# A change to a kernel

A Trainium2 kernel in raw Bass. Each change is traced through the code before it is run; then its result is given, and at the end why.

## The inputs

From the reference program:

~~~python
D_MODEL = 1024
BATCH = 1
SEQ = 512
DEPTH = 2
HEAD_DIM = 64
NSA_HEADS = 8
NSA_KV_GROUPS = 2
NSA_HPG = NSA_HEADS // NSA_KV_GROUPS
CMP_LEN = 32
CMP_STRIDE = 16
CMP_HIDDEN = 256
SEL_BLOCK = 64
SEL_TOPK = 16
WINDOW = 512
NSA_QBLOCK = 64
FORCE_BONUS = 1e4
GLA_HEADS = 4
GLA_DK = 32
GLA_DV = 64
GLA_RANK = 16
GLA_TAU = 16.0
GLA_CHUNK = 64
SG_GROUPS = 4
SG_CH = 64
SG_CHUNK = 128
NSA_W = NSA_HEADS * HEAD_DIM
GLA_W = GLA_HEADS * GLA_DV
SG_W = SG_GROUPS * SG_CH
D_MIX = NSA_W + GLA_W + SG_W
KV_W = NSA_KV_GROUPS * HEAD_DIM
IN_SIZES = (NSA_W, KV_W, KV_W, KV_W, KV_W, KV_W, KV_W, NSA_HEADS * 3,
            GLA_HEADS * GLA_DK, GLA_HEADS * GLA_DK, GLA_W, GLA_RANK, GLA_W, 2 * SG_W)
D_IN = sum(IN_SIZES)
D_FF = -(-8 * D_MODEL // (3 * 256)) * 256
ROPE_THETA = 10000.0
NORM_EPS = 1e-6
DEPTH_2 = 1
GRID_W = 64
CTX_LEN = 256
Q_BLOCK = 128
DIFF_HEADS = 4
DIFF_V_DIM = 2 * HEAD_DIM
DIFF_WIDTH = DIFF_HEADS * DIFF_V_DIM
GQA_Q_HEADS = 8
GQA_KV_HEADS = 2
def setup_inputs(seed=0):
    out = dict(first_inputs(seed))
    for name, value in second_inputs(seed + 1).items():
        if name != "x":
            out[name + "_2"] = value
    return out
def setup_inputs(seed=0):
    import zlib
    import numpy as np
    out = dict(_drawn_inputs(seed))
    spreads = {}
    factors = {'attn_norm': 4.719,
     'cmp_pos_k': 8.0,
     'cmp_pos_v': 3.573,
     'gla_b_up': 5.949,
     'gla_norm': 8.0,
     'sg_ln_g': 8.0,
     'sg_ln_b': 8.0,
     'ffn_norm': 4.953,
     'final_norm': 2.759,
     'b_mod_2': 6.382,
     'norm1_g_2': 8.0,
     'norm2_g_2': 8.0,
     'diff_lq1_2': 8.0,
     'diff_lk1_2': 8.0,
     'diff_lq2_2': 5.757,
     'diff_lk2_2': 3.771,
     'diff_subln_g_2': 8.0,
     'gqa_q_norm_g_2': 8.0,
     'gqa_k_norm_g_2': 8.0,
     'peer_wq_2': 3.835,
     'peer_subkeys_2': 3.808,
     'peer_u_2': 4.279,
     'peer_v_2': 3.805,
     'final_norm_g_2': 2.838}
    for name, (base, spread) in spreads.items():
        noise = np.random.default_rng([zlib.crc32(name.encode()), seed]).standard_normal(out[name].shape)
        drawn = base * np.exp(spread * noise) if base else spread * noise
        out[name] = __import__('jax').numpy.asarray(drawn.astype(out[name].dtype))
    for name, factor in factors.items():
        out[name] = (out[name] * factor).astype(out[name].dtype)
    return out
~~~

## The kernel

This version passes the check below. Parts that the changes do not touch are left out, as marked.

~~~python
import itertools
from contextlib import ExitStack
import numpy as np
import concourse.bass as bass
from concourse import mybir
F32 = mybir.dt.float32
BF16 = mybir.dt.bfloat16
U32 = mybir.dt.uint32
ALU = mybir.AluOpType
ACT = mybir.ActivationFunctionType
AX_X = mybir.AxisListType.X
P = 128
D = 1024
KT = D // P
S = 512
ST = S // P
CTX = 256
HD = 64
# ... lines 19 to 25 left out
Z_Q, Z_KC, Z_VC, Z_KS, Z_KW, Z_GQ, Z_GK, Z_GR, Z_U = 0, 512, 640, 768, 896, 1024, 1152, 1280, 1536
# ... lines 27 to 39 left out
def psum(nc, shape, dt):
    return nc.psum_tensor(f"psum{next(NAMES)}", shape, dt)
class Sems:
    def __init__(self, nc, ctx):
        self.nc, self.ctx = nc, ctx
    def one(self, name, credit=0):
        handle = self.ctx.enter_context(self.nc.semaphore(f"{name}_{next(NAMES)}"))
        self.ctx.callback(self.nc.gpsimd.sem_clear, handle)
        if credit:
            self.nc.gpsimd.sem_inc(handle, credit)
        return handle
    def two(self, name, credit=0):
        return [self.one(name + "0", credit), self.one(name + "1", credit)]
def wait_apart(eng, sem, value, passed):
    eng.wait_ge(sem, value)
    eng.sem_inc(passed, 1)
def paired(eng, n, body):
    if n // 2:
        with eng.Fori(0, n // 2) as p:
# ... lines 59 to 62 left out
def load_all(nc, moves):
    with ExitStack() as ctx:
        landed = Sems(nc, ctx).one("copies_landed")
# ... lines 66 to 71 left out
def rmsnorm(nc, C, src, gain, dst, n=S, shift=None, kt=KT, store=None):
    with ExitStack() as ctx:
        sem = Sems(nc, ctx)
        squares = ctx.enter_context(sbuf(nc, [P, kt, S], F32))
        root = ctx.enter_context(sbuf(nc, [P, S], F32))
        inv = ctx.enter_context(sbuf(nc, [P, S], F32))
        total = ctx.enter_context(psum(nc, [P, S], F32))
        squared, summed, rooted, inverted, scaled, done, stored = [
            sem.one(x) for x in ("squared", "summed", "rooted", "inverted", "scaled", "norm_done", "norm_stored")]
        block = ctx.enter_context(nc.Block())
        @block.scalar
        def _(act):
            for k in range(kt):
                nc.scalar.activation(squares[:, k, :n], src[:, k, :n], ACT.Square).then_inc(squared, 1)
            act.wait_ge(summed, 1)
            nc.scalar.activation(root[:, :n], total[:, :n], ACT.Sqrt, bias=C.eps[:, 0:1],
                                 scale=1.0 / (kt * P)).then_inc(rooted, 1)
        @block.tensor
        def _(pe):
            for k in range(kt):
                pe.wait_ge(squared, k + 1)
                mm = nc.tensor.matmul(total[:, :n], C.ones[:, :], squares[:, k, :n], start=(k == 0), stop=(k == kt - 1))
            mm.then_inc(summed, 1)
        @block.vector
        def _(dve):
            dve.wait_ge(rooted, 1)
            nc.vector.reciprocal(inv[:, :n], root[:, :n]).then_inc(inverted, 1)
            dve.wait_ge(inverted, 1)
            for k in range(kt):
                op = nc.vector.scalar_tensor_tensor(dst[:, k, :n], src[:, k, :n], gain[:, k:k + 1], inv[:, :n],
# ... lines 102 to 108 left out
        def _(sp):
            if store is not None:
                for k in range(kt):
                    sp.wait_ge(done if shift is not None else scaled, k + 1)
                    sp.dma_start(store[k * P:(k + 1) * P, :], dst[:, k, :n]).then_inc(stored, 16)
                sp.wait_ge(stored, 16 * kt)
def project(nc, C, weight, n, rhs, cols, dst):
    with ExitStack() as ctx:
        sem = Sems(nc, ctx)
        w = ctx.enter_context(sbuf(nc, [P, 2, KT * P], F32))
        out = ctx.enter_context(sbuf(nc, [P, 2, cols], F32))
        acc = ctx.enter_context(psum(nc, [P, 2, S], F32))
        w_landed = sem.two("w_landed")
        mm_done, evacuated, stored = sem.two("mm_done", 1), sem.two("evacuated", 1), sem.two("stored", 16)
# ... lines 123 to 150 left out
def project_tokens(nc, C, weight, width, tiles, lhs, dst):
    with ExitStack() as ctx:
        sem = Sems(nc, ctx)
        w = ctx.enter_context(sbuf(nc, [P, KT, width], F32))
        out = ctx.enter_context(sbuf(nc, [P, tiles, width], F32))
        acc = ctx.enter_context(psum(nc, [P, 2, 2 * S], F32))
        w_landed, mm_done, evacuated, stored = [sem.one(x) for x in ("w_landed", "mm_done", "evacuated", "stored")]
# ... lines 158 to 185 left out
def project_add(nc, C, weight, kt, rhs, x, gate=None):
    with ExitStack() as ctx:
        sem = Sems(nc, ctx)
        w = ctx.enter_context(sbuf(nc, [P, 2, kt * P], F32))
        acc = ctx.enter_context(psum(nc, [P, 2, S], F32))
        w_landed, mm_done, added = sem.two("w_landed"), sem.two("mm_done", 1), sem.two("added", 1)
# ... lines 192 to 199 left out
        def _(pe):
            def body(p, s):
                pe.wait_ge(added[s], p + 1)
                pe.wait_ge(w_landed[s], 16 * p + 16)
                for k in range(kt):
                    mm = nc.tensor.matmul(acc[:, s, :], w[:, s, k * P:(k + 1) * P], rhs(k),
                                          start=(k == 0), stop=(k == kt - 1))
# ... lines 207 to 216 left out
def ffn_up(nc, C, weight, h, a):
    with ExitStack() as ctx:
        sem = Sems(nc, ctx)
        w = ctx.enter_context(sbuf(nc, [P, 4, KT * P], F32))
        sig = ctx.enter_context(sbuf(nc, [P, 2, S], F32))
        acc = ctx.enter_context(psum(nc, [P, 4, S], F32))
        w_landed, gated = sem.two("w_landed"), sem.two("gated")
        mm_done, product = sem.two("mm_done", 1), sem.two("product", 1)
# ... lines 225 to 244 left out
        def _(act):
            def body(p, s):
                act.wait_ge(product[s], p + 1)
                act.wait_ge(mm_done[s], 2 * p + 2)
                nc.scalar.activation(sig[:, s, :], acc[:, 2 * s, :], ACT.Silu).then_inc(gated[s], 1)
            paired(act, FT, body)
        @block.vector
        def _(dve):
            def body(p, s):
                dve.wait_ge(gated[s], p + 1)
# ... lines 255 to 258 left out
def rope(nc, C, src, dst, n, cos, sin, rot, cols=S, col0=0, head_gain=None):
    with ExitStack() as ctx:
        sem = Sems(nc, ctx)
        z, zn, sq, a, b, out = [ctx.enter_context(sbuf(nc, [P, 2, cols], F32)) for _ in range(6)]
        turned = ctx.enter_context(psum(nc, [P, 2, S], F32))
        total = ctx.enter_context(psum(nc, [P, 2, S], F32))
        landed, squared, summed, rooted, turn_done, cos_done = [
            sem.two(x) for x in ("z_landed", "squared", "sq_summed", "rooted", "turned", "cos_done")]
        inverted, normed, sin_done, summed2 = [sem.two(x, 1) for x in ("inverted", "normed", "sin_done", "roped")]
        stored = sem.two("stored", 16)
        block = ctx.enter_context(nc.Block())
        x = zn if head_gain is not None else z
        ready, unit, first = (normed, 1, 2) if head_gain is not None else (landed, 16, 16)
        last = summed2 if cos is not None else normed
        fin = out if cos is not None else zn
        @block.sync
        def _(sp):
            def body(p, s):
                sp.wait_ge(last[s], p + 1)
                sp.dma_start(z[:, s, :], src[bass.ds((2 * p + s) * P, P), :]).then_inc(landed[s], 16)
            paired(sp, n, body)
        @block.tensor
        def _(pe):
            def body(p, s):
                if head_gain is not None:
                    pe.wait_ge(inverted[s], p + 1)
                    pe.wait_ge(squared[s], p + 1)
                    nc.tensor.matmul(total[:, s, :cols], C.ones64[:, :], sq[:, s, :],
                                     start=True, stop=True).then_inc(summed[s], 1)
                if cos is not None:
                    pe.wait_ge(sin_done[s], p + 1)
                    pe.wait_ge(ready[s], unit * p + first)
                    nc.tensor.matmul(turned[:, s, :cols], rot[:, :], x[:, s, :],
                                     start=True, stop=True).then_inc(turn_done[s], 1)
            paired(pe, n, body)
        @block.scalar
        def _(act):
            def body(p, s):
                if head_gain is not None:
                    act.wait_ge(landed[s], 16 * (p + 1))
                    nc.scalar.activation(sq[:, s, :], z[:, s, :], ACT.Square).then_inc(squared[s], 1)
                    act.wait_ge(summed[s], p + 1)
                    nc.scalar.activation(a[:, s, :], total[:, s, :cols], ACT.Sqrt, bias=C.eps[:, 0:1],
                                         scale=1.0 / HD).then_inc(rooted[s], 1)
                act.wait_ge(last[s], p + 2)
                act.dma_start(dst[bass.ds((2 * p + s) * P, P), col0:col0 + cols], fin[:, s, :]).then_inc(stored[s], 16)
            paired(act, n, body)
            for s in range(min(2, n)):
                act.wait_ge(stored[s], 16 * ((n + 1 - s) // 2) + 16)
        @block.vector
        def _(dve):
            def body(p, s):
                if head_gain is not None:
                    dve.wait_ge(rooted[s], p + 1)
                    nc.vector.reciprocal(b[:, s, :], a[:, s, :]).then_inc(inverted[s], 1)
                    dve.wait_ge(inverted[s], p + 2)
                    if cos is None:
                        dve.wait_ge(stored[s], 16 * p + 16)
                    nc.vector.scalar_tensor_tensor(zn[:, s, :], z[:, s, :], head_gain, b[:, s, :], ALU.mult,
                                                   ALU.mult).then_inc(normed[s], 1)
                    dve.wait_ge(normed[s], p + 2)
                else:
                    dve.wait_ge(landed[s], 16 * (p + 1))
                if cos is not None:
                    nc.vector.tensor_tensor(a[:, s, :], x[:, s, :], cos[:, :], ALU.mult).then_inc(cos_done[s], 1)
                    dve.wait_ge(turn_done[s], p + 1)
                    nc.vector.tensor_tensor(b[:, s, :], turned[:, s, :cols], sin[:, :], ALU.mult).then_inc(sin_done[s], 1)
                    dve.wait_ge(cos_done[s], p + 1)
                    dve.wait_ge(sin_done[s], p + 2)
                    dve.wait_ge(stored[s], 16 * p + 16)
                    nc.vector.tensor_tensor(out[:, s, :], a[:, s, :], b[:, s, :], ALU.add).then_inc(summed2[s], 1)
            paired(dve, n, body)
def attention(nc, C, steps, q_src, k_src, v_src, keys, causal, dv, dst, gate=None, acc=None,
              first=False, own_mask=None):
    kt = (keys + P - 1) // P
    kw = [min(P, keys - j * P) for j in range(kt)]
    q0 = [j * P if causal else 0 for j in range(kt)]
    with ExitStack() as ctx:
        sem = Sems(nc, ctx)
        sb = lambda shape: ctx.enter_context(sbuf(nc, shape, F32))
        q = sb([HD + 1, 4, S])
        k = sb([HD + 1, 4, kt * P])
        v = sb([P, 4, kt, P])
        gates = sb([P, 4, S])
        prob = sb([P, 2, kt, S])
# ... lines 344 to 352 stand in the diff
            "diag_made", "row_made", "row_placed", "pv_done", "max_read", "exp_read")]
# ... lines 354 to 374 stand in the diff
                for s in range(4):
                    body(p, s, s % 2, 2 * p + s // 2)
        @block.sync
        def _(sp):
            def body(p, s, w, m):
                sp.wait_ge(out_made[w], m + 1)
                sp.dma_start(q[0:HD, s, :], q_src(p, s)).then_inc(landed[s], 16)
                sp.dma_start(k[0:HD, s, 0:keys], k_src(p, s)).then_inc(landed[s], 16)
                if keys % P:
                    sp.dma_start(v[0:keys, s, 0, 0:dv], v_src(p, s)).then_inc(landed[s], 16)
                else:
                    sp.dma_start(v[:, s, :, 0:dv], v_src(p, s)).then_inc(landed[s], 16)
                if gate is not None:
                    sp.dma_start(gates[0:HD, s, :], gate(p, s)).then_inc(landed[s], 16)
            in_turn(sp, body)
        @block.tensor
        def _(pe):
            def raw_scores(p, s, w, m):
                pe.wait_ge(landed[s], 16 * loads * p + 16 * loads)
# ... lines 394 to 414 stand in the diff
                pe.wait_ge(ones_set, 1 if wide else 2)
                for j in range(kt):
                    pe.wait_ge(exp_read[j % 2], head * ((kt + 1 - j % 2) // 2) + j // 2 + 1)
                    mm = nc.tensor.matmul(shifted[0:kw[j], j % 2, q0[j]:S], k[:, s, j * P:j * P + kw[j]],
                                          q[:, s, q0[j]:S], start=True, stop=True)
                    if causal:
                        mm = nc.tensor.matmul(shifted[:, j % 2, q0[j]:q0[j] + P], C.ident_b[:, :], C.mask_k[:, :],
                                              start=False, stop=True, skip_group_check=True)
                    if own_mask is not None:
                        mm = nc.tensor.matmul(shifted[0:keys, 0, :], C.ident_b[0:keys, 0:keys], own_mask[1][0:keys, :],
# ... lines 425 to 442 stand in the diff
            if not wide:
                nc.vector.memset(v[:, :, :, HD:P], 1.0).then_inc(ones_set, 1)
            def maxima(p, s, w, m):
                head = 4 * p + s
                for t in range(ST):
                    if t == 0:
# ... lines 449 to 455 stand in the diff
                dve.wait_ge(row_made[w], m + 1)
                nc.vector.scalar_tensor_tensor(
                    diag[:, w, :, :], rowmax[:, w, :].unsqueeze(2).to_broadcast([P, ST, P]), MAX_FLOOR,
                    C.neg_ident[:, :].unsqueeze(1).to_broadcast([P, ST, P]), ALU.max,
                    ALU.mult).then_inc(diag_made[w], 1)
            def finish(p, s, w, m):
                head = 4 * p + s
                dve.wait_ge(pv_done[w], m + 2)
                dve.wait_ge(out_made[w], m + 2)
# ... lines 465 to 482 stand in the diff
                    nc.vector.tensor_tensor(acc[:, bass.ds(head, 1), :], part[0:HD, w:w + 1, :],
                                            gates[0:HD, s:s + 1, :], ALU.mult).then_inc(out_made[w], 1)
                else:
                    place = acc[:, bass.ds(head, 1), :]
                    nc.vector.tensor_tensor(part2[0:HD, w, :], part[0:HD, w, :], gates[0:HD, s, :],
# ... lines 488 to 494 stand in the diff
                act.wait_ge(row_made[w], m + 2)
                nc.scalar.activation(q[HD:HD + 1, s, :], aux[0:1, :], ACT.Copy).then_inc(row_placed[w], 1)
                act.wait_ge(pv_done[w], m + 1)
                for j in range(kt):
                    act.wait_ge(shifted_made, kt * (4 * p + s) + j + 1)
                    nc.scalar.activation(prob[0:kw[j], w, j, q0[j]:S], shifted[0:kw[j], j % 2, q0[j]:S],
                                         ACT.Exp, scale=HD ** -0.5).then_inc(exp_read[j % 2], 1)
            in_turn(act, body)
        @block.gpsimd
        def _(pool):
            if gate is None:
                def body(p, s, w, m):
                    pool.wait_ge(out_made[w], m + 3)
                    pool.dma_start(dst(p, s), part2[0:dv, w, :]).then_inc(stored[w], 16)
                    pool.wait_ge(stored[w], 16 * m + 16)
                    pool.sem_inc(out_free[w], 1)
                in_turn(pool, body)
def cast_masks(nc, src_q, src_k, cmp_q, cmp_k):
    with ExitStack() as ctx:
        sem = Sems(nc, ctx)
        q, k = ctx.enter_context(sbuf(nc, [P, ST, 32], F32)), ctx.enter_context(sbuf(nc, [32, S], F32))
        landed, cast = sem.one("landed"), sem.one("cast")
        block = ctx.enter_context(nc.Block())
        @block.sync
        def _(sp):
            sp.dma_start(q[:, :, :], src_q).then_inc(landed, 16)
            sp.dma_start(k[:, :], src_k).then_inc(landed, 16)
        @block.vector
        def _(dve):
            dve.wait_ge(landed, 32)
            nc.vector.tensor_copy(cmp_q[:, :, :], q[:, :, :]).then_inc(cast, 1)
            nc.vector.tensor_copy(cmp_k[:, :], k[:, :]).then_inc(cast, 1)
def gates_and_rank(nc, C, weight, h, gates_d, rank_d):
    with ExitStack() as ctx:
        sem = Sems(nc, ctx)
        w = ctx.enter_context(sbuf(nc, [P, KT, 40], F32))
        g, r = [ctx.enter_context(sbuf(nc, [40, S], F32)) for _ in range(2)]
        acc = ctx.enter_context(psum(nc, [P, S], F32))
        landed, mm_done, made, stored = [sem.one(x) for x in ("w_landed", "mm_done", "made", "stored")]
        block = ctx.enter_context(nc.Block())
        @block.sync
        def _(sp):
            sp.dma_start(w[:, :, :], weight).then_inc(landed, 16)
            sp.wait_ge(made, 2)
            sp.dma_start(gates_d, g[0:24, :]).then_inc(stored, 16)
            sp.dma_start(rank_d, r[24:40, :]).then_inc(stored, 16)
            sp.wait_ge(stored, 32)
        @block.tensor
        def _(pe):
            pe.wait_ge(landed, 16)
            for k in range(KT):
                mm = nc.tensor.matmul(acc[0:40, :], w[:, k, :], h[:, k, :], start=(k == 0), stop=(k == KT - 1))
            mm.then_inc(mm_done, 1)
        @block.scalar
        def _(act):
            act.wait_ge(mm_done, 1)
            nc.scalar.activation(g[:, :], acc[0:40, :], ACT.Sigmoid).then_inc(made, 1)
            nc.scalar.activation(r[:, :], acc[0:40, :], ACT.Copy).then_inc(made, 1)
def compress(nc, C, zT, w1, w2, pos, kc_d, vc_d):
    nb = NC_BLK
    with ExitStack() as ctx:
        sem = Sems(nc, ctx)
        sb = lambda shape: ctx.enter_context(sbuf(nc, shape, F32))
        raw, w1s, w2s, poss = sb([P, 4, S]), sb([P, 2, 16, 256]), sb([P, 2, 2, HD]), sb([P, 2, 16])
        bias, hid = sb([P, 4]), sb([P, 4, 2 * nb])
        kc, kcos, ksin, kout, vc = sb([HD, 2 * nb]), sb([HD, 2 * nb]), sb([HD, 2 * nb]), sb([HD, 2 * nb]), sb([nb, 2, HD])
        acc = ctx.enter_context(psum(nc, [P, 4, S], F32))
        accb = ctx.enter_context(psum(nc, [P, S], F32))
        acck = ctx.enter_context(psum(nc, [P, 2, S], F32))
        landed, hid_mm, bias_made, hid_made, kc_mm, kc_copied, turned, vc_mm, dve_done, roped, vc_made, stored = [
            sem.one(x) for x in ("landed", "hid_mm", "bias_made", "hid_made", "kc_mm", "kc_copied", "turned",
                                 "vc_mm", "parts_made", "roped", "vc_made", "stored")]
        block = ctx.enter_context(nc.Block())
        @block.sync
        def _(sp):
            n = 0
            for j in range(2):
                base = (Z_KC, Z_VC)[j]
                for g in range(2):
                    rows = zT[base + g * HD:base + (g + 1) * HD, :]
# ... lines 575 to 633 left out
def spatial_gate(nc, C, zT, ztok, w_d, b_d, lng_d, lnb_d, mix):
    G = 4
    with ExitStack() as ctx:
        sem = Sems(nc, ctx)
# ... lines 638 to 641 left out
        mean, var, root, inv = sb([P, ST]), sb([P, ST]), sb([P, ST]), sb([P, ST])
        acc = ctx.enter_context(psum(nc, [HD, G, S], F32))
        landed, act_done, dve_done, mm_done, made, stored = [
            sem.one(x) for x in ("landed", "act_done", "dve_done", "mm_done", "out_made", "stored")]
# ... lines 646 to 668 left out
        def _(dve):
            dve.wait_ge(act_done, 1)
            nc.vector.tensor_reduce(mean[:, :], vg[:, :, :], AX_X, ALU.add).then_inc(dve_done, 1)
# ... lines 672 to 676 left out
            nc.vector.tensor_reduce(var[:, :], sq[:, :, :], AX_X, ALU.add).then_inc(dve_done, 1)
            dve.wait_ge(act_done, 4)
            nc.vector.reciprocal(inv[:, :], root[:, :]).then_inc(dve_done, 1)
            dve.wait_ge(dve_done, 5)
            nc.vector.tensor_tensor(vg[:, :, :], v[:, :, :], over(inv), ALU.mult).then_inc(dve_done, 1)
# ... lines 682 to 699 left out
def gla(nc, C, zT, ztok, rank_d, wup_d, bup_d, norm_d, mix):
    H, DK = 4, 32
    with ExitStack() as ctx:
        sem = Sems(nc, ctx)
# ... lines 704 to 711 left out
        acc = ctx.enter_context(psum(nc, [P, H, S], F32))
        acc2 = ctx.enter_context(psum(nc, [P, H, S], F32))
        landed, dve_done, act_done, z_mm, level_mm, level_read, o_mm, rms_mm, made, stored = [sem.one(x) for x in (
            "landed", "dve_done", "act_done", "z_mm", "level_mm", "level_read", "o_mm", "rms_mm", "out_made", "stored")]
        factors, decayed, diffed = sem.one("factors_made"), sem.one("decayed"), sem.one("diffed")
# ... lines 717 to 729 left out
        def _(pe):
            pe.wait_ge(landed, 128)
            nc.tensor.matmul(acc[:, 0, :], wup[:, :], rank[:, :], start=True, stop=True).then_inc(z_mm, 1)
            for n, s in enumerate(levels):
# ... lines 734 to 741 left out
                elif s == 256:
# ... lines 743 to 780 left out
        def _(dve):
# ... lines 782 to 797 left out
            def make_factors(n, s):
# ... lines 799 to 808 left out
                dv = diff[:, :].rearrange("p (n s) -> p n s", s=s)
                ref = bv[:, :, half - 1:half].to_broadcast([P, S // s, half])
                nc.vector.tensor_tensor(dv[:, :, half:s], bv[:, :, half:s], ref, ALU.subtract).then_inc(diffed, 1)
                nc.vector.tensor_tensor(dv[:, :, 0:half], ref, bv[:, :, 0:half], ALU.subtract).then_inc(diffed, 1)
# ... lines 813 to 815 left out
            steps = [8]
            def take_level(n, s):
                dve.wait_ge(level_mm, n + 1)
                bank = (acc, acc2)[n % 2]
                if s <= P:
                    for h in range(H):
# ... lines 822 to 825 left out
                        steps[0] += 1
                        dve.wait_ge(dve_done, steps[0])
                        for t in range(ST):
# ... lines 829 to 833 left out
                            else:
                                op.then_inc(dve_done, 1)
                                steps[0] += 1
                        dve.wait_ge(dve_done, steps[0])
                elif s == 256:
                    nc.vector.tensor_copy(att[:, :, 0, P:2 * P], bank[:, :, 0:P]).then_inc(dve_done, 1)
                    nc.vector.tensor_copy(att[:, :, 2, 3 * P:S], bank[:, :, P:2 * P]).then_inc(level_read, 1)
                    steps[0] += 1
                else:
                    nc.vector.tensor_copy(att[:, :, 0, 2 * P:S], bank[:, :, 0:2 * P]).then_inc(dve_done, 1)
                    nc.vector.tensor_copy(att[:, :, 1, 2 * P:S], bank[:, :, 2 * P:S]).then_inc(level_read, 1)
                    steps[0] += 1
# ... lines 846 to 851 left out
            nc.vector.reciprocal(oinv[:, :, :], oroot[:, :, :]).then_inc(dve_done, 1)
            dve.wait_ge(dve_done, steps[0] + 1)
            nc.vector.scalar_tensor_tensor(osq[:, :, :], o[:, :, :], norm[:, 0:1], oinv[:, :, :], ALU.mult,
                                           ALU.mult).then_inc(dve_done, 1)
            dve.wait_ge(dve_done, steps[0] + 2)
            nc.vector.tensor_tensor(o[:, :, :], osq[:, :, :], rs[:, :, :], ALU.mult).then_inc(made, 1)
def modulation(nc, C, cvec, weight, bias, mod):
    n = 6 * KT
    with ExitStack() as ctx:
        sem = Sems(nc, ctx)
# ... lines 862 to 864 left out
        acc = ctx.enter_context(psum(nc, [P, 2, S], F32))
        c_landed, c_made = sem.one("c_landed"), sem.one("silu_made")
        w_landed, mm_done, evacuated = sem.two("w_landed"), sem.two("mm_done", 1), sem.two("evacuated", 1)
# ... lines 868 to 882 left out
        def _(pe):
            pe.wait_ge(c_made, 1)
            def body(p, s):
                pe.wait_ge(evacuated[s], p + 1)
                pe.wait_ge(w_landed[s], 16 * p + 16)
                for t in range(2):
                    for k in range(KT):
                        at = (t * KT + k) * P
                        mm = nc.tensor.matmul(acc[:, s, 2 * t:2 * t + 2], w[:, s, at:at + P], sc[:, k, :],
# ... lines 892 to 895 left out
        def _(dve):
            dve.wait_ge(c_landed, 32)
            def body(p, s):
                dve.wait_ge(mm_done[s], p + 2)
                at = bass.ds((2 * p + s) * 2, 2)
                nc.vector.tensor_tensor(mod[:, at, :], acc[:, s, 0:4].rearrange("p (t v) -> p t v", t=2),
                                        b[:, at].unsqueeze(2).to_broadcast([P, 2, 2]), ALU.add).then_inc(evacuated[s], 1)
            paired(dve, n // 2, body)
def block2_scalars(nc, C, mod, n1, n2, lqk, g1x, g1c, g2x, lam):
    with ExitStack() as ctx:
        sem = Sems(nc, ctx)
        sb = lambda shape: ctx.enter_context(sbuf(nc, shape, F32))
        n1s, n2s, l, prod, tot, e = sb([P, KT]), sb([P, KT]), sb([P, 4, HD]), sb([P, 2, HD]), sb([P, 2]), sb([P, 2])
        landed, done, exped = sem.one("landed"), sem.one("dve_done"), sem.one("exp_done")
# ... lines 910 to 917 left out
        def _(dve):
            dve.wait_ge(landed, 96)
            for g, n, at, v in ((g1x, n1s, KT, 0), (g1c, n1s, KT, 1), (g2x, n2s, 4 * KT, 0)):
                nc.vector.scalar_tensor_tensor(g[:, :], mod[:, at:at + KT, v], 1.0, n[:, :], ALU.add,
# ... lines 922 to 924 left out
            nc.vector.tensor_reduce(tot[:, :], prod[:, :, :], AX_X, ALU.add).then_inc(done, 1)
# ... lines 926 to 933 left out
def diff_combine(nc, C, od, lam, subln, mix):
    n = 4
    with ExitStack() as ctx:
        sem = Sems(nc, ctx)
        sb = lambda shape: ctx.enter_context(sbuf(nc, shape, F32))
        o, d, sq, root, inv, out, g = sb([P, 2 * n, S]), sb([P, n, S]), sb([P, n, S]), sb([P, n, S]), sb([P, n, S]), sb([P, n, S]), sb([P, 1])
        acc = ctx.enter_context(psum(nc, [P, n, S], F32))
        landed, differ, squared, summed, rooted, inverted, made, g_made, stored = [sem.one(x) for x in (
            "landed", "differ", "squared", "summed", "rooted", "inverted", "made", "gain_made", "stored")]
# ... lines 943 to 951 left out
        def _(dve):
# ... lines 953 to 959 left out
            for h in range(n):
                dve.wait_ge(rooted, h + 1)
                nc.vector.reciprocal(inv[:, h, :], root[:, h, :]).then_inc(inverted, 1)
                dve.wait_ge(inverted, h + 1)
                nc.vector.scalar_tensor_tensor(out[:, h, :], d[:, h, :], g[:, 0:1], inv[:, h, :], ALU.mult,
                                               ALU.mult).then_inc(made, 1)
        @block.scalar
        def _(act):
# ... lines 968 to 970 left out
            for h in range(n):
                act.wait_ge(summed, h + 1)
# ... lines 973 to 975 left out
        def _(pe):
            for h in range(n):
                pe.wait_ge(squared, h + 1)
                nc.tensor.matmul(acc[:, h, :], C.ones[:, :], sq[:, h, :], start=True, stop=True).then_inc(summed, 1)
def turn(nc, C, count, src, take):
    with ExitStack() as ctx:
        sem = Sems(nc, ctx)
        ps = ctx.enter_context(psum(nc, [P, 4, S], F32))
        turned, taken = sem.one("turned"), sem.one("taken")
# ... lines 985 to 996 left out
def peer_pick(nc, C, qT, keys, stream, weights):
    T = TOPK
    with ExitStack() as ctx:
        sem = Sems(nc, ctx)
# ... lines 1001 to 1008 left out
        found, exps, tot, inv, shifted = sb([P, 2, ST * T]), sb([P, ST, T]), sb([P, ST]), sb([P, ST]), sb([P, ST, T])
        ps = ctx.enter_context(psum(nc, [P, 2, S], F32))
        landed, exp_done, dve_done, passed = [sem.one(x) for x in ("landed", "exp_done", "dve_done", "waits_passed")]
        mm_done, copied, topped = [sem.one(x, 1) for x in ("mm_done", "copied", "topped")]
# ... lines 1013 to 1016 left out
        def _(sp):
            with sp.Fori(0, PH) as h:
                sp.wait_ge(mm_done, h + 1)
                for p in range(2):
                    sp.dma_start(q[:, p, :], qT[bass.ds((2 * h + p) * P, P), :]).then_inc(landed, 16)
                    sp.dma_start(kk[:, p, :], keys[2 * h + p]).then_inc(landed, 16)
# ... lines 1023 to 1043 left out
        def _(dve):
            nc.vector.memset(stream[:, 2 * ST * PICKS:], 0)
            with dve.Fori(0, PH) as h:
# ... lines 1047 to 1082 left out
                for p in range(2):
# ... lines 1084 to 1093 left out
                    did(nc.vector.tensor_reduce(found[:, p, :], hot2[:, :, :], AX_X, ALU.add))
# ... lines 1095 to 1102 left out
                did(nc.vector.tensor_reduce(tot[:, :], exps[:, :, :], AX_X, ALU.add))
                after()
                did(nc.vector.reciprocal(inv[:, :], tot[:, :]))
                after()
                did(nc.vector.tensor_tensor(weights[:, :, cols], exps[:, :, :],
                                            inv[:, :].unsqueeze(2).to_broadcast([P, ST, T]), ALU.mult))
# ... lines 1109 to 1112 left out
def peer_experts(nc, C, h_tok, stream, weights, u, v, y):
    with ExitStack() as ctx:
        sem = Sems(nc, ctx)
# ... lines 1116 to 1121 left out
        gathered = [sem.one(f"gathered{r}") for r in range(RING)]
        used = [sem.one(f"used{r}", 1) for r in range(RING)]
        picked, tile_set, dots_kept, gelu_done, w_made, w_set = [sem.one(x) for x in (
            "picked", "tile_set", "dots_kept", "gelu_done", "w_made", "w_set")]
        y_kept = sem.one("y_kept", 1)
        passed, passed_pool = sem.one("vector_waits_passed"), sem.one("pool_waits_passed")
        block = ctx.enter_context(nc.Block())
        def steps(eng, t, f, body):
            with eng.Fori(0, GROUPS // 2) as g:
# ... lines 1131 to 1133 left out
        def _(pool):
            with pool.Fori(0, ST) as t:
                for f, table in ((0, u), (1, v)):
# ... lines 1137 to 1144 left out
                    steps(pool, t, f, body)
# ... lines 1146 to 1151 left out
        def _(dve):
# ... lines 1153 to 1156 left out
            with dve.Fori(0, ST) as t:
# ... lines 1158 to 1171 left out
                steps(dve, t, 0, dot)
# ... lines 1173 to 1187 left out
                steps(dve, t, 1, add)
                dve.wait_ge(used[RING - 1], 2 * GROUPS * (t + 1) + 1)
                nc.vector.tensor_copy(y[:, t, :], acc[:, :]).then_inc(y_kept, 1)
INPUTS = dict(
# ... lines 1192 to 1199 left out
    gq_g=(P, 1), gk_g=(P, 1), wq=(2 * PH, P, D), keys=(2 * PH, P, NKEY),
# ... lines 1201 to 1205 left out
def build(nc, A, out, stop=None):
    with ExitStack() as ctx:
# ... lines 1208 to 1211 left out
        C.ones, C.ident, C.neg_ident, C.ones64 = sb([P, P]), sb([P, P]), sb([P, P]), sb([P, P])
        C.ident_b, C.mask_q, C.mask_k = sb([P, P], BF16), sb([P, P], BF16), sb([P, P], BF16)
        C.eps = sb([P, 1])
        with ExitStack() as c2:
            sem = Sems(nc, c2)
            landed, made = sem.one("consts_landed"), sem.one("consts_made")
            mask_q, mask_k = [c2.enter_context(sbuf(nc, [P, P], F32)) for _ in range(2)]
            block = c2.enter_context(nc.Block())
            @block.sync
            def _(sp):
                for dst, name in ((C.ident, "c_ident"), (C.ones64, "c_ones64"), (mask_q, "c_mask_q"),
# ... lines 1223 to 1225 left out
            def _(dve):
# ... lines 1227 to 1229 left out
                nc.vector.tensor_copy(C.ident_b[:, :], C.ident[:, :]).then_inc(made, 1)
                nc.vector.tensor_copy(C.mask_q[:, :], mask_q[:, :]).then_inc(made, 1)
# ... lines 1232 to 1241 left out
def block1(nc, A, C, xT, hT, stop):
# ... lines 1243 to 1248 left out
    with nc.Fori(0, DEPTH) as l:
# ... lines 1250 to 1264 left out
        with ExitStack() as ctx:
# ... lines 1266 to 1271 left out
            attention(nc, C, 2, q_src, lambda g, s: kc_d[g], lambda g, s: vc_d[g], NC_BLK, False, HD, None,
                      gate=gate(0), acc=heads, first=True, own_mask=(cmp_q, cmp_k))
# ... lines 1274 to 1300 left out
def block2(nc, A, C, xT, hT):
# ... lines 1302 to 1307 left out
    with ExitStack() as ctx:
# ... lines 1309 to 1313 left out
        part = lambda j, v: mod[:, j * KT:(j + 1) * KT, v]
        rmsnorm(nc, C, xT, g1x, hT, shift=part(0, 0))
        project(nc, C, A["w2_fm"], Y_ROWS // P, lambda k: hT[:, k, :], S, y)
        project_tokens(nc, C, A["w2_tm"], Y2_COLS, ST, lambda k, t: hT[:, k, t * P:(t + 1) * P], ytok[CTX:N2, :])
        with ExitStack() as c2:
            ctxT = c2.enter_context(sbuf(nc, [P, KT, CTX], F32))
            load_all(nc, [(ctxT[:, k, :], A["ctxT"][k * P:(k + 1) * P, :]) for k in range(KT)])
            rmsnorm(nc, C, ctxT, g1c, hT, n=CTX, shift=part(0, 1))
# ... lines 1322 to 1344 left out
        project_add(nc, C, A["w2_out"], KT, lambda k: hT[:, k, :], xT, gate=part(2, 0))
        rmsnorm(nc, C, xT, g2x, hT, shift=part(3, 0))
        project(nc, C, A["wq"], 2 * PH, lambda k: hT[:, k, :], S, qp)
        with ExitStack() as c2:
# ... lines 1349 to 1351 left out
            with ExitStack() as c3:
                C.iota = c3.enter_context(sbuf(nc, [P, TOPK], F32))
                load_all(nc, [(C.iota[:, :], A["c_iota"])])
                peer_pick(nc, C, qp, A["keys"], stream, weights)
            h_tok, yt = sb2([P, ST, D]), sb2([P, ST, D])
            at = lambda i: (i // KT, slice(i % KT * P, (i % KT + 1) * P), i % KT, slice(i // KT * P, (i // KT + 1) * P))
            def to_tokens(dve, i, tile):
                t, cols, k, toks = at(i)
                return nc.vector.tensor_copy(h_tok[:, t, cols], tile)
            turn(nc, C, ST * KT, lambda i: hT[:, at(i)[2], at(i)[3]], to_tokens)
            peer_experts(nc, C, h_tok, stream, weights, A["peer_u"], A["peer_v"], yt)
            def add_back(dve, i, tile):
                t, cols, k, toks = at(i)
                return nc.vector.scalar_tensor_tensor(xT[:, k, toks], tile, mod[:, 5 * KT + k, 0:1], xT[:, k, toks],
                                                      ALU.mult, ALU.add)
            turn(nc, C, ST * KT, lambda i: yt[:, at(i)[0], at(i)[1]], add_back)
# ... lines 1368 to 1371 left out
def constants():
# ... lines 1373 to 1386 left out
    def table(pos, half):
        inv = (1.0 / (f(10000.0) ** (np.arange(half, dtype=f) / f(half)))).astype(f)
        ang = (pos.astype(f)[None, :] * inv[:, None]).astype(f)
# ... lines 1390 to 1419 left out
def laid_out(I):
# ... lines 1421 to 1458 left out
    a["keys"] = I["peer_subkeys_2"][0].reshape(2 * PH, NKEY, P).transpose(0, 2, 1)
# ... lines 1460 to 1475 left out
~~~

## The check

Each version is built for the chip and then run in the instruction-level simulator with its race detector on. The run must end, and the outputs must be finite and agree with the reference within bounds. A version can fail by a data race, a semaphore race, a deadlock, NaN or inf, wrong values, a read of memory that it has not written, or a refusal by the build. The simulator fills memory that was never written with NaN and refuses most reads of bytes that still belong to an earlier tile. The race detector takes semaphore waits and drains, with what follows from them, as order. Queue order serves between TensorE's matmuls and transposes, except in the row-tile case below; on another engine it does not order a compute instruction's write after an earlier compute instruction's read, whatever the distance. It also counts as data races, when nothing orders them, two engines on one PSUM bank and 32-partition quadrant, reads included; two matmuls from different row tiles of one tiling mode into one bank and quadrant; and two Pool instructions in which different Q7 cores both read or both write the same 16 partitions, the cores being counted from each operand's start partition. A wait on an engine's compute instruction covers its earlier compute instructions. Most reads of SBUF or PSUM bytes last written under another tensor's name are refused, padding included.

## Change 1, to the kernel above

~~~diff
--- before.py
+++ after.py
@@ -344,9 +344,10 @@
         rowmax = sb([P, 2, ST])
         diag = sb([P, 2, ST, P])
         den, inv, part, part2 = [sb([P, 2, S]) for _ in range(4)]
-        scores = ctx.enter_context(psum(nc, [P, 2, 2 * S], F32))
+        scores = ctx.enter_context(psum(nc, [P, 3 * S], F32))
+        stride = max(S, kt * P)
         shifted = ctx.enter_context(psum(nc, [P, 2, S], F32))
-        summed = ctx.enter_context(psum(nc, [P, S], F32))
+        summed = ctx.enter_context(psum(nc, [P, 2, S], F32))
         aux = ctx.enter_context(psum(nc, [P, S], F32))
         landed = [sem.one(f"qkv_landed{s}") for s in range(4)]
         diag_made, row_made, row_placed, pv_done, max_read, exp_read = [sem.two(x, 1) for x in (
@@ -354,21 +355,25 @@
         out_made = sem.two("out_made", 2)
         stored, out_free = sem.two("out_stored"), sem.two("out_free", 1)
         scores_made, shifted_made, ones_set = sem.one("scores_made"), sem.one("shifted_made"), sem.one("ones_set")
-        den_floored, inverted, gated, read_out = [sem.one(x, c) for x, c in (
-            ("den_floored", 0), ("inverted", 0), ("gated", 0), ("read_out", 1))]
+        den_floored, inverted, gated = [sem.one(x, c) for x, c in (
+            ("den_floored", 0), ("inverted", 1), ("gated", 0))]
+        read_out = sem.two("read_out", 1)
         loads = 3 + (gate is not None)
         wide = dv == P
         block = ctx.enter_context(nc.Block())
-        def ahead(eng, early, late):
-            at = lambda p, s: (p, s, s % 2, 2 * p + s // 2)
-            early(*at(0, 0))
+        def ahead(eng, by, early, late):
+            def at(p, s):
+                p, s = (p, s) if s < 4 else (p + 1, s - 4)
+                return p, s, s % 2, 2 * p + s // 2
+            for s in range(by):
+                early(*at(0, s))
             with eng.Fori(0, steps - 1) as p:
                 for s in range(4):
-                    early(*(at(p, s + 1) if s < 3 else at(p + 1, 0)))
+                    early(*at(p, s + by))
                     late(*at(p, s))
             for s in range(4):
-                if s < 3:
-                    early(*at(steps - 1, s + 1))
+                if s + by < 4:
+                    early(*at(steps - 1, s + by))
                 late(*at(steps - 1, s))
         def in_turn(eng, body):
             with eng.Fori(0, steps) as p:
@@ -394,21 +399,24 @@
                 for t in range(ST):
                     n = (t + 1) * P if causal else keys
                     pe.wait_ge(max_read[t % 2], 2 * (4 * p + s) + t // 2 + 1)
-                    for c in range(0, n, S):
-                        wide_c = min(S, n - c)
-                        mm = nc.tensor.matmul(scores[:, t % 2, c:c + wide_c], q[0:HD, s, t * P:(t + 1) * P],
-                                              k[0:HD, s, c:c + wide_c], start=True, stop=True)
+                    base = t % 2 * stride
+                    edges = [base] + [x for x in (S, 2 * S) if base < x < base + n] + [base + n]
+                    for c, e in zip(edges, edges[1:]):
+                        mm = nc.tensor.matmul(scores[:, c:e], q[0:HD, s, t * P:(t + 1) * P],
+                                              k[0:HD, s, c - base:e - base], start=True, stop=True)
                     if causal:
-                        mm = nc.tensor.matmul(scores[:, t % 2, n - P:n], C.ident_b[:, :], C.mask_q[:, :],
+                        mm = nc.tensor.matmul(scores[:, base + n - P:base + n], C.ident_b[:, :], C.mask_q[:, :],
                                               start=False, stop=True, skip_group_check=True)
                     if own_mask is not None:
-                        mm = nc.tensor.matmul(scores[:, t % 2, 0:keys], C.ident_b[:, :], own_mask[0][:, t, 0:keys],
+                        mm = nc.tensor.matmul(scores[:, base:base + keys], C.ident_b[:, :], own_mask[0][:, t, 0:keys],
                                               start=False, stop=True, skip_group_check=True)
                     mm.then_inc(scores_made, 1)
             def finish(p, s, w, m):
                 head = 4 * p + s
                 pe.wait_ge(diag_made[w], m + 2)
-                pe.wait_ge(read_out, head + 1)
+                pe.wait_ge(row_placed[1 - w], m + 1 + w)
+                if wide:
+                    pe.wait_ge(inverted, head + 1)
                 nc.tensor.matmul(aux[0:1, :], C.ones[:, 0:1], diag[:, w, :, :],
                                  start=True, stop=True).then_inc(row_made[w], 1)
                 pe.wait_ge(row_placed[w], m + 2)
@@ -425,18 +433,20 @@
                                               start=False, stop=True, skip_group_check=True)
                     mm.then_inc(shifted_made, 1)
                     if j > 0:
-                        values(head, s, w, j - 1)
-                mm = values(head, s, w, kt - 1)
+                        values(head, s, w, m, j - 1)
+                mm = values(head, s, w, m, kt - 1)
                 if wide:
                     for j in range(kt):
                         mm = nc.tensor.matmul(aux[:, :], C.ones[:, :], prob[:, w, j, :],
                                               start=(j == 0), stop=(j == kt - 1))
                 mm.then_inc(pv_done[w], 1)
-            def values(head, s, w, j):
+            def values(head, s, w, m, j):
                 pe.wait_ge(exp_read[j % 2], head * ((kt + 1 - j % 2) // 2) + j // 2 + 2)
-                return nc.tensor.matmul(summed[:, q0[j]:S], v[0:kw[j], s, j, :], prob[0:kw[j], w, j, q0[j]:S],
+                if j == 0:
+                    pe.wait_ge(read_out[w], m + 1)
+                return nc.tensor.matmul(summed[:, w, q0[j]:S], v[0:kw[j], s, j, :], prob[0:kw[j], w, j, q0[j]:S],
                                         start=(j == 0), stop=(j == kt - 1))
-            ahead(pe, raw_scores, finish)
+            ahead(pe, 1, raw_scores, finish)
         @block.vector
         def _(dve):
             nc.vector.memset(k[HD:HD + 1, :, :], 1.0).then_inc(ones_set, 1)
@@ -449,7 +459,7 @@
                         dve.wait_ge(diag_made[w], m + 1)
                     dve.wait_ge(scores_made, 4 * head + t + 1)
                     n = (t + 1) * P if causal else keys
-                    nc.vector.tensor_reduce(rowmax[:, w, t:t + 1], scores[:, t % 2, 0:n], AX_X,
+                    nc.vector.tensor_reduce(rowmax[:, w, t:t + 1], scores[:, t % 2 * stride:t % 2 * stride + n], AX_X,
                                             ALU.max).then_inc(max_read[t % 2], 1)
                 dve.wait_ge(max_read[0], 2 * head + 3)
                 dve.wait_ge(max_read[1], 2 * head + 3)
@@ -465,18 +475,18 @@
                 if wide:
                     nc.vector.reciprocal(inv[:, w, :], aux[:, :]).then_inc(inverted, 1)
                 elif own_mask is not None:
-                    nc.vector.tensor_scalar(den[0:HD, w, :], summed[HD:P, :], 1e-30, None,
+                    nc.vector.tensor_scalar(den[0:HD, w, :], summed[HD:P, w, :], 1e-30, None,
                                             ALU.max).then_inc(den_floored, 1)
                     dve.wait_ge(den_floored, head + 1)
                     nc.vector.reciprocal(inv[0:HD, w, :], den[0:HD, w, :]).then_inc(inverted, 1)
                 else:
-                    nc.vector.reciprocal(inv[0:HD, w, :], summed[HD:P, :]).then_inc(inverted, 1)
-                dve.wait_ge(inverted, head + 1)
+                    nc.vector.reciprocal(inv[0:HD, w, :], summed[HD:P, w, :]).then_inc(inverted, 1)
+                dve.wait_ge(inverted, head + 2)
                 if gate is None:
                     dve.wait_ge(out_free[w], m + 1)
-                nc.vector.tensor_tensor(part[0:dv, w, :], summed[0:dv, :], inv[0:dv, w, :],
-                                        ALU.mult).then_inc(read_out, 1)
-                dve.wait_ge(read_out, head + 2)
+                nc.vector.tensor_tensor(part[0:dv, w, :], summed[0:dv, w, :], inv[0:dv, w, :],
+                                        ALU.mult).then_inc(read_out[w], 1)
+                dve.wait_ge(read_out[w], m + 2)
                 if gate is None:
                     nc.vector.tensor_copy(part2[0:dv, w, :], part[0:dv, w, :]).then_inc(out_made[w], 1)
                 elif first:
@@ -488,7 +498,7 @@
                                             ALU.mult).then_inc(gated, 1)
                     dve.wait_ge(gated, head + 1)
                     nc.vector.tensor_tensor(place, part2[0:HD, w:w + 1, :], place, ALU.add).then_inc(out_made[w], 1)
-            ahead(dve, maxima, finish)
+            ahead(dve, 2, maxima, finish)
         @block.scalar
         def _(act):
             def body(p, s, w, m):
~~~

### Trace

1. The diff in order.
- `scores`: [P, 2, 2S] becomes [P, 3S], with new `stride = max(S, kt * P)`. `summed`: [P, S] becomes [P, 2, S].
- Semaphores: `inverted` gets credit 1; `read_out` becomes a pair with credit 1 each.
- `ahead` takes `by`, the number of heads the early part leads.
- PE `raw_scores`: the base is `t % 2 * stride` and matmuls are cut at bank edges 512 and 1024; the mask matmuls are rebased.
- PE `finish`: the single `read_out` wait gives way to `row_placed[1 - w]`, plus `inverted` if wide.
- `values`: gets `m`, waits `read_out[w]` at j = 0, and writes `summed[:, w]`.
- DVE `maxima`: reads at the new base. DVE `finish`: reads `summed[:, w]`; its `inverted` and `read_out` counts are adjusted.
- PE runs 1 head ahead, DVE runs 2.

2. PSUM space. F32 with S = 512 makes S one 2 KiB bank. `scores` takes 3 banks, `shifted` 2, `summed` 2 and `aux` 1: 8 banks, 16,384 bytes, which is exactly the whole of a partition. The old total was 4 + 2 + 1 + 1 = 8. It fits.

3. Does the new `ahead` visit every head once? With by = 2 and steps = 2, the early part runs 0, 1; the loop at p = 0 gives early 2, late 0, early 3, late 1, early 4, late 2, early 5, late 3. For s = 2, `at(p, 4)` becomes (p + 1, 0), w = 0, m = 2p + 2. The tail gives early 6, late 4, early 7, late 5, late 6, late 7. Each appears once, in order. With by = 1 the sequence is the old one.

4. Can the longer DVE lead deadlock? DVE runs max0, max1, max2, fin0, max3, fin1. PE runs raw0, raw1, fin0, raw2, fin1. max2 needs raw2, which needs PE fin0.
- PE fin0 waits: `diag_made[0]` >= 2 from max0; `row_placed[1]` >= 1 by credit; `inverted` >= 1 by credit; `read_out[0]` >= 1 by credit. None needs DVE fin0.
- PE fin1 in the wide case waits `inverted` >= 2, from DVE fin0. That follows max2, and raw2 stands before PE fin1, so it is reachable.
- max2 waits `row_made[0]` >= 2, m being 1; PE fin0 makes it.
- The load of head 4 (s = 0, m = 2) waits `out_made[0]` >= 3, which DVE fin0 supplies from credit 2. raw4 stands after PE fin2, whose `read_out[0]` >= 2 also comes from DVE fin0.
The middle trips shift these counts evenly. No cycle appears in the printed waits.

5. Is `aux` still protected now that the old wait is gone? Head 1 (w = 1, m = 0) waits `row_placed[0]` >= 0 + 1 + 1 = 2, which is head 0's ACT copy. Head 2 (w = 0, m = 1) waits `row_placed[1]` >= 2, head 1's copy. When wide, DVE also reads `aux` for its reciprocal; head 1 waits `inverted` >= 2, credit plus head 0's reciprocal. Both readers are covered by `pe.wait_ge(row_placed[1 - w], m + 1 + w)` and the `inverted` wait.

6. Does `summed` conflict? Slots w = 0 and 1 are different banks. Head 2's first `values` waits `read_out[0]` >= 2, head 0's last read of that slot. DVE's earlier reciprocal from it is covered too, because that multiply waits for it through `inverted` >= head + 2. DVE's own `read_out[w]` >= m + 2 has credit 1 and m + 1 increments. The count is right, and only DVE increments either semaphore.

7. `scores` with up to 512 keys. kt is 1 or 4, and stride is 512. Even t use columns 0 to 511, bank 0; odd t use 512 to 1023, bank 1. For base 512 and n = 512, `512 < 512` and `1024 < 1024` are both false, so one matmul remains. Reuse of bank 0 by t = 2 waits `max_read[0]` >= 2 for head 0, which is credit plus the t = 0 reduction. The causal mask lands inside the same bank. These shapes are clean.

8. `scores` with more than 512 keys. Block 2 puts its token projection at `ytok[CTX:N2, :]` with S tokens after CTX = 256, so N2 = 768. Its attention calls are left out, but the replaced loop `for c in range(0, n, S)` and the old width 2S were for that length. Then kt = 6 and stride = 768.
- t = 0: base 0, n = 768, edges [0, 512, 768]: banks 0 and 1.
- t = 1: base 768, end 1536, edges [768, 1024, 1536]: banks 1 and 2.
The byte ranges are disjoint, but bank 1 (columns 512 to 1023) belongs to both buffers. No matmul crosses a bank, so the instructions themselves are legal.

9. What orders PE's write at t = 1 against DVE's read at t = 0? PE's only wait inside the loop is `pe.wait_ge(max_read[t % 2], 2 * (4 * p + s) + t // 2 + 1)`. For head 0, t = 1 it is `max_read[1]` >= 1, met by the credit. The t = 0 reduction increments `max_read[0]`, which PE asks for only at t = 2. DVE meanwhile passes `scores_made` >= 1 and reads `scores[:, 0:768]`, bank 1 included, on all partitions. PE's matmul into 768:1024 writes bank 1 with nothing between them.

10. Does a later trip save it? At t = 2 PE waits `max_read[0]` >= 2, the t = 0 reduction. It then writes 0:512 and 512:768, while DVE may be reading t = 1 at 768:1536, again through bank 1; the t = 1 read is awaited only at t = 3. At head 1, t = 0 waits `max_read[0]` >= 3, the t = 2 reduction of head 0, and t = 3's read of bank 1 is open. So the overlap repeats throughout. The Trainium skill's PSUM page says that TensorE writing and VectorE reading one bank and quadrant at once is a collision even at disjoint columns, and that the guard must go by bank, not address.

11. Could the shared bank also spoil values through accumulation bits? `start=True` at t = 1 clears the bits of bank 1, but t = 0's matmul there is a complete group, and clearing leaves data alone. With no causal or own mask at this length nothing accumulates later. The fault is the conflict, not a lost sum.

12. Weighing. Counts, `aux`, `summed`, head order and PSUM size hold, and block 1's lengths keep the two score buffers in separate banks. The 768-key attention packs two buffers into three banks, and the semaphores still treat them as independent, so PE and DVE are unordered on the middle bank at nearly every t. The only reservation is that the block 2 calls are unprinted. The forecast is a data race by PSUM bank conflict on `scores`.

Verdict before the run: it fails with a data race (chance of passing: 4 in 100).

### Result

The version failed with a data race.

~~~text
PsumBankConflict: PSUM bank conflict (core 0): DVE READ(psum663) and the earlier PE WRITE(psum663) both use PSUM bank 1, partitions 0-31, and nothing orders them: the earlier instruction is PE instruction #3810 and engine DVE is only synchronized with PE instructions through #3809.
Prior Instruction I-6496 :  PE Matmult wait:S[max_read1_680]>=1 out=[dt.float32@psum663_set+768:[[1536, 128], [1, 256]]] in=[dt.float32@sbuf653_set:[[3072, 64], [1, 256]], dt.float32@sbuf652_set+128:[[2048, 64], [1, 128]]] start_tensor_calc=True stop_tensor_calc=True tile_size=(64, 128) tile_position=(0, 0) 
Current Instruction I-6903 : DVE TensorReduce wait:S[scores_made_689]>=1 out=[dt.float32@sbuf657_set:[[8, 128], [1, 1]]] in=[dt.float32@psum663_set:[[1536, 128], [1, 768]]] op=AluOpType.max axis=AxisListType.X  update:S[max_read0_679]++1
~~~

## Trying a fix

Steps 9 and 10 found this. PE I-6496 writes 256 columns at 768 and waits only `max_read[1]` >= 1, the credit; DVE I-6903 reads columns 0 to 767 and increments `max_read0`. Bank 1 needs the preceding reduction awaited, at every t.

~~~diff
--- before.py
+++ after.py
@@ -403,4 +403,6 @@
                     edges = [base] + [x for x in (S, 2 * S) if base < x < base + n] + [base + n]
                     for c, e in zip(edges, edges[1:]):
+                        if stride > S and c // S == 1:
+                            pe.wait_ge(max_read[(t - 1) % 2], 2 * (4 * p + s) + (t - 1) // 2 + 2)
                         mm = nc.tensor.matmul(scores[:, c:e], q[0:HD, s, t * P:(t + 1) * P],
                                               k[0:HD, s, c - base:e - base], start=True, stop=True)
~~~

Before its piece in bank 1, PE waits for `max_read` counts 2h+1, 2h+2, 2h+2 and 2h+3 at t = 0 to 3 of head h: with the credit, exactly the preceding reduction. That reduction needs only scores already made, and DVE's row wait for head h is met by a PE `finish` before `raw_scores` of h, so no cycle appears. PSUM stays at 8 banks. The remaining risk is a second fault hidden by this early one. Chance of passing: 88 in 100.

The patched version passed the check.

The run confirms that the patch cures the bank 1 fault and exposes no second one; it was not run on a chip. At 768 keys it gives up overlap: at odd t, PE's bank 2 piece also stands behind the preceding reduction, though issuing it first would leave it free. "That reduction needs only scores already made" is false: at t = 0 the reduction also waits `diag_made[w]`, a count that DVE itself made two heads earlier, and it stands in DVE's queue behind the `finish` of head h - 3. PE's `finish` of that head comes before `raw_scores` of h, so no cycle follows. The `- 1` cases at t = 0, 2 and 3 were not tested alone.

## Why change 1 failed

The Trainium skill's PSUM page sets the guard per bank and quadrant, disjoint columns included. By that page a chip is harmed when the two accesses meet in time: an error status, and colliding reads that mostly return wrong data. The failing version was not run on a chip.

Before the change, `[P, 2, 2 * S]` kept the two score slots two whole banks apart, so one `max_read` semaphore per slot was enough.

The trace in hindsight. The forecast before the first run was right, and steps 8, 9 and 10 decided it; they hold. Step 8 inferred 768 keys from `ytok[CTX:N2, :]`, the block 2 calls being left out; the message settles it by the size of DVE's read.

Step 11's "With no causal or own mask at this length" rested on the same unseen calls. The message bears out half of it: a causal call would read 128 columns at t = 0. An own mask would put one matmul into `scores[:, 0:768]`, across a bank, ahead of I-6496, and the run reached I-6496, so none is used at this length.

The patched version keeps the new `ahead`, the `row_placed` and `inverted` waits and the two-slot `summed`, and it passed, which supports steps 3 to 6.

To carry over. When PSUM double buffers are packed to save banks, compute each slot's first and last bank at every length used. Slots guarded by separate semaphores must not share a bank on the same quadrant, even if their columns are disjoint, unless the two engines' accesses to the shared bank are ordered across the slots too: each write after the other slot's earlier reads, and each read after the other slot's earlier writes.
